# A change to a kernel

A Trainium2 kernel in Tile. Each change is traced through the code before it is run; then its result is given, and at the end why.

## The inputs

From the reference program:

~~~python
D_MODEL = 2048
BATCH = 1
SEQ = 256
DEPTH = 2
HEAD_DIM = 128
ROPE_THETA = 10000.0
BLOCK_Q = 128
EPS = 1e-6
NEG_INF = -1e30
A_HEADS = 8
A_KV_HEADS = 2
IDX_HEADS = 16
IDX_DIM = 128
IDX_TOPK = 256
CONV_CH = 1024
CONV_WIDTH = 31
C_HEADS = 8
N_BRANCH = 3
A_WIDTH = A_HEADS * HEAD_DIM
A_KV_WIDTH = A_KV_HEADS * HEAD_DIM
C_WIDTH = C_HEADS * HEAD_DIM
SPLITS = (A_WIDTH, A_KV_WIDTH, A_KV_WIDTH, A_WIDTH,
          IDX_HEADS * IDX_DIM, IDX_DIM, IDX_HEADS,
          2 * CONV_CH, CONV_CH,
          C_WIDTH, C_WIDTH, C_WIDTH, C_WIDTH,
          N_BRANCH * D_MODEL)
IN_WIDTH = sum(SPLITS)
kernel_name = "hybrid_dsa_conformer_stickbreak_block"
_drawn_inputs = setup_inputs
def setup_inputs(seed: int = 0) -> dict:
    key = jax.random.key(seed)
    ks = jax.random.split(key, 14)
    f32 = jnp.float32
    nrm = lambda k, shape, scale: jax.random.normal(k, shape, f32) * scale
    return {
        "x": nrm(ks[0], (BATCH, SEQ, D_MODEL), 1.0),
        "norm_w": 1.0 + nrm(ks[1], (DEPTH, D_MODEL), 0.02),
        "w_in": nrm(ks[2], (DEPTH, D_MODEL, IN_WIDTH), D_MODEL ** -0.5),
        "conv_w": nrm(ks[3], (DEPTH, CONV_WIDTH, 1, CONV_CH), CONV_WIDTH ** -0.5),
        "conv_b": nrm(ks[4], (DEPTH, CONV_CH), 0.01),
        "conv_ln_w": 1.0 + nrm(ks[5], (DEPTH, CONV_CH), 0.02),
        "conv_ln_b": nrm(ks[6], (DEPTH, CONV_CH), 0.01),
        "w_a_out": nrm(ks[7], (DEPTH, A_WIDTH, D_MODEL), A_WIDTH ** -0.5),
        "w_b_out": nrm(ks[8], (DEPTH, CONV_CH, D_MODEL), CONV_CH ** -0.5),
        "w_c_out": nrm(ks[9], (DEPTH, C_WIDTH, D_MODEL), C_WIDTH ** -0.5),
        "w_out": nrm(ks[10], (DEPTH, D_MODEL, D_MODEL), (2.0 * D_MODEL) ** -0.5),
        "final_norm_w": 1.0 + nrm(ks[11], (D_MODEL,), 0.02),
    }
def setup_inputs(seed=0):
    import zlib
    import numpy as np
    out = dict(_drawn_inputs(seed))
    spreads = {}
    factors = {'norm_w': 4.499, 'conv_b': 8.0, 'conv_ln_w': 8.0, 'conv_ln_b': 8.0, 'final_norm_w': 2.91}
    for name, (base, spread) in spreads.items():
        noise = np.random.default_rng([zlib.crc32(name.encode()), seed]).standard_normal(out[name].shape)
        drawn = base * np.exp(spread * noise) if base else spread * noise
        out[name] = __import__('jax').numpy.asarray(drawn.astype(out[name].dtype))
    for name, factor in factors.items():
        out[name] = (out[name] * factor).astype(out[name].dtype)
    return out
~~~

## The kernel

This version passes the check below. Parts that the changes do not touch are left out, as marked.

~~~python
from contextlib import ExitStack, nullcontext
from functools import partial
import concourse.bass as bass
import concourse.tile as tile
from concourse import mybir
from concourse._compat import with_exitstack
F32 = mybir.dt.float32
F32R = mybir.dt.float32r
U16 = mybir.dt.uint16
AF = mybir.ActivationFunctionType
ALU = mybir.AluOpType
AX = mybir.AxisListType
P = 128
S = 256
NT = S // P
D = 2048
KD = D // P
CW = 1024
KC = CW // P
DEPTH = 2
NH = 8
NIH = 16
TOPK = 64
TAPS = 31
PRE = 2
EV, EV2 = (3,), (5,)
URGENT = 10 ** 6
EPS = 1e-6
NEG = -1e30
TAKEN = -3e38
RATES = (1.6, 1.05, 1.95)
LEAD = 2
TURN = (4, 4)
FAST = ((0, 0), (0, 1))
SCALE = float(128 ** -0.5)
WI_SCALE = float(16 ** -0.5 * 128 ** -0.5)
O_QA, O_KA, O_VA, O_ZA = 0, 1024, 1280, 1536
O_QI, O_KI, O_WI = 2560, 4608, 4736
O_UA, O_UG, O_ZB = 4752, 5776, 6800
O_QC, O_KC, O_VC, O_ZC, O_G = 7824, 8848, 9872, 10896, 11920
P_CW, P_CB, P_LW, P_LB, P_END = 0, 248, 256, 264, 272
C_NW, C_ID, C_ONE, C_CB, C_SM, C_UP, C_MEAN, C_COS, C_SIN, C_PR = (
    0, 32, 160, 288, 544, 672, 800, 928, 1184, 1440)
C_END = C_PR + DEPTH * P_END
@with_exitstack
def trunk(ctx: ExitStack, tc: tile.TileContext, x, xt, w_in, w_a, w_b, w_c, w_out,
          fnw, consts, out):
    nc = tc.nc
    cp = ctx.enter_context(tc.tile_pool(name="consts", bufs=1))
    wp = ctx.enter_context(tc.tile_pool(name="weights", bufs=1))
    sp = ctx.enter_context(tc.tile_pool(name="slots", bufs=1))
    tp = ctx.enter_context(tc.tile_pool(name="temps", bufs=1))
    dp = ctx.enter_context(tc.tile_pool(name="scratch", bufs=1, space=bass.MemoryType.DRAM))
    ap = ctx.enter_context(tc.tile_pool(name="acc", bufs=2, space=bass.MemoryType.PSUM))
    mp = ctx.enter_context(tc.tile_pool(name="mm", bufs=2, space=bass.MemoryType.PSUM))
    cst = cp.tile([P, C_END], F32, name="cst")
    xin = x.rearrange("(t p) d -> p t d", p=P)
    first = [None]
    def queued():
        return tc.issue_after(first[0].ins) if first[0] is not None else nullcontext()
    idle = tp.tile([P, P], F32, tag="dg", bufs=1, name="idle")
    nc.vector.memset(idle, 0.0)
    eps = cp.tile([P, 1], F32, name="eps")
# ... lines 64 to 68 left out
    upper_r, ones_r = (cp.tile([P, P], F32R, name=n) for n in ("upper_r", "ones_r"))
    def heads(a, n):
        return a.unsqueeze(1).to_broadcast([a.shape[0], n, a.shape[-1]])
    smask2 = heads(cst[:, C_SM:C_SM + P], 2)
    cos2 = heads(cst[:, C_COS:C_COS + S], 2)
    sin2 = heads(cst[:, C_SIN:C_SIN + S], 2)
    uid = [0]
    def nm(s):
        uid[0] += 1
        return f"{s}_{uid[0]}"
    def slot(dt=F32):
        return sp.tile([P, KC, S], dt, tag="s8", bufs=12, name=nm("s8"))
    def big():
        return [slot(), slot()]
    def at(b, k):
        return b[k // KC][:, k % KC, :]
    def parts(n, own=()):
        own = list(own)
        return own + [slot(F32R).rearrange("p (k w) t -> p k w t", w=2) for _ in range(n // 4 - len(own))]
    def part(b, i, k, n=1, ts=slice(0, S)):
        return b[k // 4][:, k % 4:k % 4 + n, i, ts]
    def hi(b, k, n=1, ts=slice(0, S)):
        return part(b, 0, k, n, ts)
    def lo(b, k, n=1, ts=slice(0, S)):
        return part(b, 1, k, n, ts)
    def split_at(b, k, n, src, ts=slice(0, S)):
        split(hi(b, k, n, ts), lo(b, k, n, ts), src)
    def mm_tile():
        return mp.tile([P, 1024], F32, tag="mm", name=nm("mm"))
    def acc_tile():
        return ap.tile([P, 2, 512], F32, tag="acc", name=nm("acc"))
    def t4(dt=F32):
        return tp.tile([P, 1024], dt, tag="t4", bufs=6, name=nm("t4"))
    def ev():
        return tp.tile([P, 512], F32, tag="ev", bufs=3, name=nm("ev"))
    def small(w=16, bufs=8):
        return tp.tile([P, w], F32, tag=f"sm{w}", bufs=bufs, name=nm("sm"))
    waiting = []
    count = [0]
    stages = []
    def advance(e):
        try:
            e[1] = count[0] + next(e[0])
        except StopIteration:
            (stages if e in stages else turns).remove(e)
    turns = []
    def background(mm):
        for e in turns + stages[:2]:
            if e[1] <= count[0]:
                with tc.issue_after(mm.ins):
                    advance(e)
                break
    def settle():
        while turns:
            advance(turns[0])
    def words():
        return tp.tile([P, 2048], U16, tag="t4", bufs=6, name=nm("t4"))
    def turn_in(src, dst, then=None):
        own = words()
        rows = own.rearrange("p (t w d) -> p t w d", t=NT, w=2)
        s16 = src.bitcast(U16).rearrange("p t (d w) -> p t d w", w=2)
        with tc.high_priority():
            for i in range(2):
                nc.scalar.copy(rows[:, :, i, :], s16[:, :, :, i])
        def steps():
            yield TURN[0]
            cols = words()
            for t in range(NT):
                nc.sync.dma_start(cols.rearrange("p (g t) -> p g t", g=8)[:, :, t * P:(t + 1) * P],
                                  own[:, t * 1024:(t + 1) * 1024], transpose=True)
            yield TURN[1]
            halves_ = cols.rearrange("p (w f t) -> p w f t", w=2, f=4)
            d16 = dst.bitcast(U16).rearrange("p f (t w) -> p f t w", w=2)
            nc.vector.tensor_copy(d16[:, :, :, 1], halves_[:, 1])
            nc.scalar.copy(d16[:, :, :, 0], halves_[:, 0])
            if then is not None:
                then()
        turns.append([steps(), count[0] + 0])
        advance(turns[-1])
    def start(gen):
        stages.append([gen, 0])
    def finish():
        while stages:
            advance(stages[0])
    hold = [False]
    def drain(after):
        if hold[0]:
            return
        while waiting and waiting[0][0] <= 0:
            with tc.issue_after(after.ins):
                for f in waiting.pop(0)[1]:
                    f()
            break
        for it in waiting:
            it[0] -= 1
    def flush():
        while waiting:
            for f in waiting.pop(0)[1]:
                f()
    newest = [None]
    landed = [None]
    def paced(dst, src):
        mark = small(1, 2)
        seen = nc.gpsimd.tensor_copy(mark, landed[0][:, 0, 0:1])
        with tc.issue_after(seen.ins):
            nc.gpsimd.dma_start(dst, src)
    def operands(shape):
        return tuple(wp.tile(shape, F32R, tag=t, bufs=3, name=nm(t)) for t in ("wh", "wl"))
    def load_unit(w, k0, kn, segs, dst=None):
        n = sum(c for _, c in segs)
        raw = wp.tile([P, kn, n], F32, tag="raw", bufs=6, name=nm("raw"))
        landed[0] = raw
        if dst is None:
            dst = operands([P, kn, n])
        count[0] += 1
        with tc.high_priority():
            o = 0
            for c0, c in segs:
                src = w[k0 * P:(k0 + kn) * P, c0:c0 + c].rearrange("(k p) c -> p k c", p=P)
                if count[0] == 2:
                    nc.scalar.dma_start(raw[:, :, o:o + c], src)
                else:
                    with queued():
                        dma = nc.sync.dma_start(raw[:, :, o:o + c], src)
                    if count[0] <= 9:
                        first[0] = dma
                o += c
            if count[0] == 9:
                with queued():
                    first[0] = nc.sync.dma_start(cst[:, C_ID:], consts[:, C_ID:])
        return (raw, *dst)
    def high(u):
        with tc.high_priority():
            nc.scalar.copy(u[1], u[0])
    def low(u):
        with tc.high_priority():
            sub = nc.vector.tensor_sub(u[2], u[0], u[1].bitcast(F32))
        drain(sub)
    def unit(*args, **kw):
        u = load_unit(*args, **kw)
        high(u)
        low(u)
        return u[1:]
    def mult(o, lhsT, rhs, start, stop):
        newest[0] = nc.tensor.matmul(o, lhsT, rhs, start=start, stop=stop, skip_group_check=True)
        return newest[0]
    def chunk_T(w, c0, n, act, nk, t0=0):
        acc = acc_tile()
        nf = n // P
        nt = S - t0
        ku = min(8, 1024 // n)
        for k0 in range(0, nk, ku):
            wh, wl = unit(w, k0, ku, [(c0, n)])
            for k in range(ku):
                both = act[(k0 + k) // 4][:, (k0 + k) % 4, :, t0:]
                for f in range(nf):
                    mult(acc[:, f, :2 * nt].rearrange("p (w t) -> p w t", w=2), wh[:, k, f * P:(f + 1) * P],
                         both, k0 + k == 0, False)
            for k in range(ku):
                for f in range(nf):
                    mm = mult(acc[:, f, :nt], wl[:, k, f * P:(f + 1) * P], hi(act, k0 + k)[:, 0, t0:],
                              False, k0 + k == nk - 1)
            background(mm)
        return acc[:, :nf, :2 * nt]
    def total(acc, dst):
        with tc.high_priority():
            nt = acc.shape[2] // 2
            nc.scalar.copy(dst, acc[:, :, nt:])
            nc.vector.tensor_add(dst, acc[:, :, :nt], dst)
    def summed(acc):
        nf = acc.shape[1]
        v = ev()[:, :nf * acc.shape[2] // 2]
        v3 = v.rearrange("p (f t) -> p f t", f=nf)
        total(acc, v3)
        return v, v3
# ... lines 244 to 260 left out
    def token_products(accs, n, w_, act, k0, ku, nk, ts):
        for i, j in ((0, 0), (1, 0), (0, 1)):
            for t, acc in zip(ts, accs):
                for k in range(ku):
                    a = part(act, i, k0 + k, 1, slice(t * P, (t + 1) * P))[:, 0, :]
                    mm = mult(acc[:, :n], a, w_[j][:, k, :], k0 + k == 0 and i == 0 and j == 0,
                              k0 + k == nk - 1 and j == 1)
        return mm
    def chunk_steps(w, segs, act, nk, ku=2):
        acc = acc_tile()
        n = sum(c for _, c in segs)
        accs = [acc[:, t, :] for t in range(NT)]
        for k0 in range(0, nk, ku):
            background(token_products(accs, n, unit(w, k0, ku, segs), act, k0, ku, nk, range(NT)))
            yield
        return accs
    def chunk_W(w, c0, act):
        acc = acc_tile()
        for k0 in range(0, KD, 2):
            background(token_products([acc[:, t, :] for t in range(NT)], 512, unit(w, k0, 2, [(c0, 512)]), act, k0, 2, KD,
                                      range(NT)))
        return acc
    def chunk_N(*args, **kw):
        steps = chunk_steps(*args, **kw)
        while True:
            try:
                next(steps)
            except StopIteration as e:
                return e.value
    def rsqrt_mean(ssum, n, buf=None):
        w_ = ssum.shape[-1]
        if buf is None:
            buf = small(8)[:, :4 * w_]
        if not isinstance(buf, tuple):
            buf = tuple(buf[:, i * w_:(i + 1) * w_] for i in range(4))
        r, m, a, b = buf
        with tc.high_priority(offset=URGENT):
            nc.scalar.activation(r, ssum, AF.Sqrt, scale=1.0 / n, bias=eps)
            nc.vector.tensor_scalar(m, ssum, 1.0 / n, EPS, op0=ALU.mult, op1=ALU.add)
# ... lines 300 to 304 left out
    def warm_sqrt():
        d = small(1, 2)
        tc.keep_in_program_order(nc.scalar.activation(d, eps, AF.Sqrt))
    def diag_cols(r):
        dg = tp.tile([P, S], F32, tag="dg", bufs=1, name=nm("dg"))
        with tc.high_priority(offset=URGENT):
            for t in range(NT):
                nc.vector.tensor_scalar(dg[:, t * P:(t + 1) * P], ident, r[:, t:t + 1], None, op0=ALU.mult)
        return dg
    def split(h, l, src):
        nc.scalar.copy(h, src)
        nc.vector.tensor_sub(l, src, h.bitcast(F32))
    def pair(n):
        return tuple(tp.tile([P, n], F32R, tag=t, bufs=2, name=nm(t)) for t in ("ph", "pl"))
    def rope(acc, dst):
        a, a3 = summed(acc)
        nh, nt = a3.shape[1:]
        sw = ev()[:, :nh * nt]
        with tc.high_priority():
            nc.scalar.copy(sw[0:64, :], a[64:128, :])
            nc.scalar.copy(sw[64:128, :], a[0:64, :])
            s3 = sw.rearrange("p (h t) -> p h t", h=nh)
            nc.vector.tensor_mul(dst, a3, cos2[:, :nh, S - nt:])
            nc.vector.tensor_mul(s3, s3, sin2[:, :nh, S - nt:])
            nc.vector.tensor_add(dst, dst, s3)
    def sigmoid_of(a):
        sg = ev()
        with tc.high_priority():
            nc.scalar.activation(sg, a, AF.Sigmoid)
        return sg.rearrange("p (h t) -> p h t", h=2)
    def gate(c0, o, b, w, hx, park=None):
        for k in range(0, KC, 2):
            a, a3 = summed(chunk_T(w, c0 + k * P, 256, hx, KD))
            sg = sigmoid_of(a)
            with tc.high_priority():
                nc.vector.tensor_mul(a3, a3, sg)
                nc.vector.tensor_mul(a3, a3, o[:, k:k + 2, :])
                split_at(b, k, 2, a3)
            if park is not None:
                nc.gpsimd.dma_start(park[:, k:k + 2], part(b, slice(0, 2), k, 2))
    def taps(yT, cv, pr, c0, q):
        d = TAPS - 1 - q
        last = d == 0
        o = cv[:, c0:c0 + 4, :] if last else t4().rearrange("p (c t) -> p c t", c=4)
        for i in range(4):
            c = c0 + i
            wq = pr[:, P_CW + c * TAPS + q:P_CW + c * TAPS + q + 1]
            if last:
                nc.scalar.activation(o[:, i, :], yT[:, c, :], AF.Identity, scale=wq,
                                     bias=pr[:, P_CB + c:P_CB + c + 1])
            else:
                nc.scalar.activation(o[:, i, :S - d], yT[:, c, :S - d], AF.Copy, scale=wq)
        if not last:
            to = cv[:, c0:c0 + 4, d:]
            nc.vector.tensor_add(to, to, o[:, :, :S - d])
    def x_squares(xc, ssq, q, ts, offset=URGENT):
        n = xc[0].shape[-1]
        sq = ev()
        with tc.high_priority(offset=offset):
            for xt, t in zip(xc, ts):
                nc.scalar.activation(sq[:, :n], xt, AF.Square, accum_out=ssq[:, t, q:q + 1])
    def x_turn(xc, ps=None, k0=0, k1=4):
        if ps is None:
            ps = mm_tile().rearrange("p (k t) -> p k t", t=S)
        for kk in range(k0, k1):
            for i in range(NT):
                nc.tensor.transpose(ps[:, kk, i * P:(i + 1) * P], xc[:, i, kk * P:(kk + 1) * P], ident)
        return ps
    def x_parts(ps, xn, k, nw, n):
        xT, ux = xn
        xs = xT[k // KC][:, k % KC:k % KC + n, :]
        nc.vector.tensor_mul(xs, ps, nw[:, k:k + n].unsqueeze(2).to_broadcast([P, n, S]))
        split_at(ux, k, n, xs)
    def ssq_total(ssq):
        s = small(2)[:, :ssq.shape[1]]
        with tc.high_priority(offset=URGENT):
            nc.vector.reduce_sum(s, ssq, axis=AX.X)
        return s
    x1 = dp.tile([NT, P, D], F32, name="x1")
    parked = [dp.tile([P, KC, 2, S], F32R, name=f"parked{b}") for b in range(3)]
    gates = [dp.tile([NT, P, D], F32, name=f"gates{b}") for b in range(3)]
    xn = (big(), parts(KD))
    def load_x(k, eng=nc.sync):
        with tc.high_priority(offset=URGENT), queued() if eng is nc.sync else nullcontext():
            dma = eng.dma_start(xn[0][k // KC][:, k % KC:k % KC + 2, :], xt[:, k:k + 2, :])
        if eng is nc.sync:
            first[0] = dma
    load_x(0, nc.scalar)
    with tc.high_priority(offset=URGENT):
        nc.scalar.dma_start(cst[:, :C_ID], consts[:, :C_ID])
    warm_sqrt()
    ssq = None
    tail = None
    for layer in range(DEPTH):
        w = w_in[layer]
        nw = cst[:, C_NW + layer * KD:C_NW + (layer + 1) * KD]
        pr = cst[:, C_PR + layer * P_END:C_PR + (layer + 1) * P_END]
        hx = parts(KD)
        xT, ux = xn
        rb = tp.tile([P, S], F32, tag="rb", bufs=1, name=nm("rb"))
        seg = [[(O_UG, 512)], [(O_UA, 512)]]
        with tc.manual_schedule(engines={nc.vector.engine}), ExitStack() as order:
            def scale_x(i):
                k = i * 2
                xs = xT[k // KC][:, k % KC:k % KC + 2, :]
                if layer:
                    nc.vector.tensor_mul(xs, xs, heads(rb, 2))
                else:
                    for j in range(2):
                        nc.vector.scalar_tensor_tensor(xs[:, j, :], xs[:, j, :], nw[:, k + j:k + j + 1], rb,
                                                       op0=ALU.mult, op1=ALU.mult)
                nc.scalar.copy(hi(hx, k, 2), xs)
            def low_x(i):
                k = i * 2
                xs = xT[k // KC][:, k % KC:k % KC + 2, :]
                nc.vector.tensor_sub(lo(hx, k, 2), xs, hi(hx, k, 2).bitcast(F32))
            def spread(v):
                rps = mm_tile()
                with tc.high_priority(offset=URGENT), tc.issue_after(newest[0].ins):
                    nc.tensor.matmul(rps[:, :S], ones, v, start=True, stop=True)
                if layer:
                    nc.scalar.copy(rb, rps[:, :S])
                else:
                    work = t4()
                    rsqrt_mean(rps[:, :S], D, (rb, *(work[:, i * S:(i + 1) * S] for i in range(3))))
# ... lines 430 to 450 left out
            def load(n=1):
                for _ in range(n):
                    if todo:
                        loaded.append(load_unit(w, *todo.pop(0)))
            def convert(n=1):
                for _ in range(n):
                    if loaded:
                        u = loaded.pop(0)
                        high(u)
                        low(u)
                        ready.append(u)
            def advance_units(k0):
                load()
                convert()
                return next_unit(k0), None
            def next_unit(k0):
                _, wh, wl = ready.pop(0)
                return [(k0 + k, (wh[:, k, :], wl[:, k, :])) for k in range(wh.shape[1])]
            state = {}
            def x_high(k):
                for j in range(k, k + 2):
                    nc.scalar.activation(hi(ux, j)[:, 0, :], xT[j // KC][:, j % KC, :], AF.Copy, scale=nw[:, j:j + 1])
            def x_low(k):
                for j in range(k, k + 2):
                    nc.vector.scalar_tensor_tensor(lo(ux, j)[:, 0, :], xT[j // KC][:, j % KC, :], nw[:, j:j + 1],
                                                   hi(ux, j)[:, 0, :].bitcast(F32), op0=ALU.mult, op1=ALU.subtract)
# ... lines 477 to 490 left out
            def step(k):
                x_high(k)
                high(loaded[0])
                x_low(k)
                low(loaded[0])
                ready.append(loaded.pop(0))
                for q in {4: (0,), 6: (2, 4), 8: (6,), 10: (8,), 12: (10, 12), 14: (14,)}.get(k, ()):
                    x_square(q)
            def start_0(k0):
                if k0 == 0:
# ... lines 501 to 506 left out
                    for _ in range(7):
                        nc.tensor.matmul(ps[:, :P], idle, idle, start=True, stop=True)
                    nc.vector.tensor_copy(loaded[0][1], loaded[0][0])
                    x_high(0)
# ... lines 511 to 516 left out
                    def between():
                        step(2)
                        load_x(6)
                        load()
                    return next_unit(0) + next_unit(1), between
                if k0 < 14:
# ... lines 523 to 525 left out
                    load()
                    return next_unit(k0), None
                state["dg"] = state["sq2"][:, :S]
                nc.vector.tensor_reduce(state["dg"], state["sq"].rearrange("p (k t) -> p t k", t=S), op=ALU.add,
                                        axis=AX.X)
                return advance_units(k0)
            def start_1(k0):
                if k0 == 2:
                    x_parts(x_turn(tail), xn, 12, nw, 4)
                if k0 == 14:
                    state["dg"] = diag_cols(rsqrt_mean(ssq_total(ssq), D))
                return advance_units(k0)
            if layer == 0:
                todo[0:1] = [(0, 1, seg[0]), (1, 1, seg[0])]
                order.enter_context(tc.manual_schedule(engines={nc.scalar.engine, nc.tensor.engine}))
            else:
                load(PRE)
                convert(PRE)
            ga = chunk_first(ux, (start_0, start_1)[layer])
            order.close()
            ua = chunk_first(ux, follow)
        with tc.high_priority():
            scale_x(KD // 2 - 1)
            low_x(KD // 2 - 2)
            low_x(KD // 2 - 1)
        if layer == 0:
            for d, v in ((upper_r, upper), (ones_r, ones)):
                nc.vector.tensor_copy(d, v)
        yT, cv = slot(), slot()
        for j in range(2):
            for i in range(2):
                c0 = j * 4 + i * 2
                dst = yT[:, c0:c0 + 2, :]
                if j == 0:
                    with tc.high_priority():
                        nc.vector.tensor_mul(dst, ua[i], sgs[i].rearrange("p (h t) -> p h t", h=2))
                else:
                    sg = sigmoid_of(summed(chunk_T(w, O_UG + c0 * P, 256, hx, KD))[0])
                    a = summed(chunk_T(w, O_UA + c0 * P, 256, hx, KD))[1]
                    with tc.high_priority():
                        nc.vector.tensor_mul(dst, a, sg)
            for q in reversed(range(TAPS)):
                waiting.append([4, [partial(taps, yT, cv, pr, j * 4, q)]])
                if q % 4 == 0:
                    waiting.append([4, []])
        qcT = slot()
        for h in range(0, NH, 4):
            q4 = qcT[:, h:h + 4, :]
            turn_in(chunk_W(w, O_QC + h * P, hx), q4, partial(nc.scalar.mul, q4, q4, SCALE))
        kcT, vc = slot(), slot()
        for h in range(0, NH, 4):
            turn_in(chunk_W(w, O_KC + h * P, hx), kcT[:, h:h + 4, :])
        vcr = vc.rearrange("p a b -> p (a b)").rearrange("p (t f) -> p t f", t=NT)
        for j in range(2):
            a = chunk_N(w, [(O_VC + j * 512, 512)], hx, KD)
            for t in range(NT):
                with tc.high_priority():
                    nc.scalar.copy(vcr[:, t, j * 512:(j + 1) * 512], a[t])
        def diag(b):
            return (b[:, :512].rearrange("p (h t) -> p h t", h=2)[:, :, 0:P],
                    b[:, 512:768].rearrange("p (h t) -> p h t", h=2))
        def stick(h0, qcT=qcT, kcT=kcT, vcr=vcr, diag=diag):
            ps = mm_tile()
            for q in range(2):
                nc.tensor.matmul(ps[:, q * S:(q + 1) * S], kcT[:, h0 + q, 0:P], qcT[:, h0 + q, :],
                                 start=True, stop=True)
            for q in range(2):
                nc.tensor.matmul(ps[:, 512 + q * P:512 + (q + 1) * P], kcT[:, h0 + q, P:S],
                                 qcT[:, h0 + q, P:S], start=True, stop=True)
            nk, lb = t4(), t4()
            ab = nc.scalar.activation(nk[:, :768], ps[:, :768], AF.Abs)
            with tc.issue_after(ab.ins):
# ... lines 598 to 607 left out
            split(*pr_, nk[:, :768])
            yield 10
            pc = mm_tile()
            for i, v in enumerate(pr_):
                nc.tensor.matmul(pc[:, :512], upper_r, v[:, :512], start=i == 0, stop=False)
            for i, v in enumerate(pr_):
                nc.tensor.matmul(pc[:, :512].rearrange("p (h t) -> p h t", h=2)[:, :, P:S], ones_r,
                                 v[:, 512:768].rearrange("p (h t) -> p h t", h=2), start=False, stop=i == 1)
            for i, v in enumerate(pr_):
                nc.tensor.matmul(pc[:, 512:768], upper_r, v[:, 512:768], start=i == 0, stop=i == 1)
            nc.vector.tensor_sub(lb[:, :768], lb[:, :768], pc[:, :768])
            nc.scalar.activation(lb[:, :768], lb[:, :768], AF.Exp)
            for d in diag(lb):
                nc.vector.tensor_mul(d, d, smask2)
            yield 5
            po = mm_tile()
            for q in range(2):
                vs_ = slice((h0 + q) * P, (h0 + q + 1) * P)
                nc.tensor.matmul(po[:, q * S:(q + 1) * S], vcr[:, 0, vs_], lb[:, q * S:(q + 1) * S],
                                 start=True, stop=False)
                nc.tensor.matmul(po[:, q * S + P:(q + 1) * S], vcr[:, 1, vs_],
                                 lb[:, 512 + q * P:512 + (q + 1) * P], start=False, stop=True)
            nc.scalar.copy(qcT[:, h0:h0 + 2, :], po[:, :512].rearrange("p (h t) -> p h t", h=2))
        settle()
        for h0 in range(0, NH, 2):
            start(stick(h0))
        hold[0] = True
        kk_ = t4()
        kaT = kk_[:, :2 * S].rearrange("p (c t) -> p c t", c=2)
        kiT = kk_[:, 2 * S:3 * S].rearrange("p (c t) -> p c t", c=1)
        rope(chunk_T(w, O_KI, P, hx, KD), kiT)
        va_ = t4(F32R).rearrange("p (i t d) -> p i t d", i=2, t=NT)
        va = [va_[:, i] for i in range(2)]
        wi = small(NT * NIH, 2).rearrange("p (t h) -> p t h", t=NT)
        a = chunk_N(w, [(O_VA, 256), (O_WI, NIH)], hx, KD)
        for t in range(NT):
            with tc.high_priority():
                split(va[0][:, t, :], va[1][:, t, :], a[t][:, :256])
                nc.scalar.mul(wi[:, t, :], a[t][:, 256:256 + NIH], WI_SCALE)
        rope(chunk_T(w, O_KA, 256, hx, KD), kaT)
        qaT = slot()
        for h in range(0, NH, 2):
            rope(chunk_T(w, O_QA + h * P, 256, hx, KD), qaT[:, h:h + 2, :])
        finish()
        qiT = big()
        for b in qiT:
            nc.gpsimd.memset(b[:, :, :TOPK], 0.0)
        for h in range(0, NIH, 2):
            rope(chunk_T(w, O_QI + h * P, 256, hx, KD, TOPK), qiT[h // KC][:, h % KC:h % KC + 2, TOPK:])
        hold[0] = False
        bias = {}
        def index(t, qiT=qiT, kiT=kiT, wi=wi, bias=bias):
            n = (t + 1) * P
            cb = cst[:, C_CB + S - n:C_CB + S]
            sc = tp.tile([P, S], F32, tag="sc", bufs=2, name=nm("sc"))
            bs = tp.tile([P, S], F32, tag="bias", bufs=2, name=nm("bias"))
            for g in range(NIH // 4):
                ps = mm_tile()
                for q in range(4):
                    hd = g * 4 + q
                    nc.tensor.matmul(ps[:, q * n:(q + 1) * n], at(qiT, hd)[:, t * P:(t + 1) * P],
                                     kiT[:, 0, :n], start=True, stop=True)
                rl = t4()
                nc.scalar.activation(rl[:, :4 * n], ps[:, :4 * n], AF.Relu)
                for q in range(4):
                    hd = g * 4 + q
                    nc.vector.scalar_tensor_tensor(sc[:, :n], rl[:, q * n:(q + 1) * n], wi[:, t, hd:hd + 1],
                                                   cb if hd == 0 else sc[:, :n], op0=ALU.mult, op1=ALU.add)
                yield 2
            for _ in range(TOPK // 8):
                m8 = small(8)
# ... lines 679 to 685 left out
        def early(b, j):
            a = chunk_N(w, [(O_G + b * D + j * 512, 512)], hx, KD)
            sg_ = t4().rearrange("p (t d) -> p t d", t=NT)
            with tc.high_priority():
                for t in range(NT):
                    nc.scalar.activation(sg_[:, t, :], a[t], AF.Sigmoid)
            nc.gpsimd.dma_start(gates[b][:, :, j * 512:(j + 1) * 512].rearrange("t p d -> p t d"), sg_)
        for j in range(0, 2):
            early(1, j)
        finish()
        def attend(t, c, qaT=qaT, kaT=kaT, va=va, bias=bias):
            n = (t + 1) * P
            ts_ = slice(t * P, (t + 1) * P)
            ps = mm_tile()
            for q in range(4):
                nc.tensor.matmul(ps[:, q * n:(q + 1) * n], qaT[:, c * 4 + q, ts_], kaT[:, c, :n],
                                 start=True, stop=True)
            lg = t4()
            l3 = lg[:, :4 * n].rearrange("p (h s) -> p h s", h=4)
            nc.vector.scalar_tensor_tensor(l3, ps[:, :4 * n].rearrange("p (h s) -> p h s", h=4), SCALE,
                                           heads(bias[t][:, :n], 4), op0=ALU.mult, op1=ALU.add)
            mx, sm = small(4), small(4)
            nc.vector.tensor_reduce(mx, l3, op=ALU.max, axis=AX.X, negate=True)
            for q in range(4):
                nc.scalar.activation(l3[:, q, :], l3[:, q, :], AF.Exp, bias=mx[:, q:q + 1],
                                     accum_out=sm[:, q:q + 1])
            nc.vector.reciprocal(sm, sm)
            nc.vector.tensor_mul(l3, l3, sm.unsqueeze(2).to_broadcast([P, 4, n]))
            yield 5
            pst = mm_tile()
            for s in range(t + 1):
# ... lines 717 to 720 left out
            split(ph[:, :4 * n], pl[:, :4 * n], pst[:, :4 * n])
            yield 3
            po = mm_tile()
            for s in range(t + 1):
                for i, (u, v) in enumerate(((va[0], ph), (va[0], pl), (va[1], ph))):
                    nc.tensor.matmul(po[:, :512], u[:, s, c * P:(c + 1) * P], v[:, s * 512:(s + 1) * 512],
                                     start=s == 0 and i == 0, stop=s == t and i == 2)
            nc.scalar.copy(qaT[:, c * 4:c * 4 + 4, ts_], po[:, :512].rearrange("p (h t) -> p h t", h=4))
        for t in range(NT):
            for c in range(2):
                start(attend(t, c))
        for j in range(2, 4):
            early(1, j)
        finish()
        flush()
        def conv_norm(cv=cv, pr=pr):
            work = t4()
            def fold(w_, first, second):
                w4 = w_.rearrange("p (c t) -> p c t", c=4)
                nc.vector.tensor_add(w4, first, second)
                nc.vector.tensor_add(w_[:, :512], w_[:, :512], w_[:, 512:])
                nc.vector.tensor_add(w_[:, :S], w_[:, :S], w_[:, S:2 * S])
                return w_[:, :S]
            s1 = fold(work, cv[:, :4, :], cv[:, 4:, :])
            yield 3
            ps = mm_tile()
            nc.tensor.matmul(ps[:, :S], mean_w, s1, start=True, stop=True)
            sq = [t4().rearrange("p (c t) -> p c t", c=4) for _ in range(2)]
            for i in range(2):
                cs = cv[:, i * 4:i * 4 + 4, :]
                nc.vector.tensor_sub(cs, cs, heads(ps[:, :S], 4))
                nc.scalar.activation(sq[i], cs, AF.Square)
            s2 = fold(work, *sq)
            yield 6
            vs = mm_tile()
            nc.tensor.matmul(vs[:, :S], mean_w, s2, start=True, stop=True)
            r = rsqrt_mean(vs[:, :S], 1, t4())
            for i in range(2):
                cs = cv[:, i * 4:i * 4 + 4, :]
                nc.vector.tensor_mul(cs, cs, heads(r, 4))
                sg = t4()
                for c in range(4):
                    cc = i * 4 + c
                    lw, lb = pr[:, P_LW + cc:P_LW + cc + 1], pr[:, P_LB + cc:P_LB + cc + 1]
                    nc.scalar.activation(sg[:, c * S:(c + 1) * S], cs[:, c, :], AF.Sigmoid, bias=lb, scale=lw)
                    nc.vector.tensor_scalar(cs[:, c, :], cs[:, c, :], lw, lb, op0=ALU.mult, op1=ALU.add)
                nc.vector.tensor_mul(cs, cs, sg.rearrange("p (c t) -> p c t", c=4))
        start(conv_norm())
        gc = parts(KC)
        gate(O_ZC, qcT, gc, w, hx, parked[2])
        ga = parts(KC)
        gate(O_ZA, qaT, ga, w, hx, parked[0])
        finish()
        gb = parts(KC)
        fast = FAST
        mix = [slot(F32R).rearrange("p a b -> p (a b)").rearrange("p (k i t) -> p k i t", k=KC, i=2)
               for _ in range(4)]
        def mixtures():
            for h in range(2):
                f = []
                for u in range(2):
                    v = t4().rearrange("p (k t) -> p k t", k=4)
                    nc.vector.tensor_add(v, hx[2 * u + h][:, :, 0, :].bitcast(F32), hx[2 * u + h][:, :, 1, :].bitcast(F32))
                    f.append(v)
                (a11, a21), (a12, a22) = ((v[:, :, :P], v[:, :, P:]) for v in f)
                m1, m2 = (t4().rearrange("p (n k t) -> p n k t", n=2, k=4) for _ in range(2))
                yield 1
                for n, (o, x_, y_, op) in enumerate((
                        (m1[:, 0], a21, a22, ALU.subtract), (m1[:, 1], m1[:, 0], a11, ALU.subtract),
                        (m2[:, 0], a12, m1[:, 1], ALU.add), (m2[:, 1], a11, a21, ALU.subtract))):
                    nc.vector.tensor_tensor(o, x_, y_, op=op)
                    split(mix[n][:, 4 * h:4 * h + 4, 0, :], mix[n][:, 4 * h:4 * h + 4, 1, :], o)
                    yield 1
        start(mixtures())
        gate(O_ZB, cv, gb, w, hx)
        mg = [v.rearrange("p a b -> p (a b)").rearrange("p (j t d) -> p j t d", j=2, t=NT) for v in big()]
        def turn(j, mg=mg):
            yield 1
            ps = mm_tile().rearrange("p (k t) -> p k t", t=S)
            for kk in range(4):
                for t in range(NT):
                    nc.tensor.transpose(ps[:, kk, t * P:(t + 1) * P], mg[j // 2][:, j % 2, t, kk * P:(kk + 1) * P],
                                        ident)
            mx[j], = parts(4)
            with tc.high_priority():
                split_at(mx, j * 4, 4, ps)
        mx = [None] * 4
        back = []
        def unpark(b):
            g = parts(KC)
            back.extend(partial(paced, g[k // 4][:, k % 4], parked[b][:, k]) for k in range(KC))
            return g
        kind = [0]
        def combine(gate_of=None):
            gx = gb
            for n, b in enumerate((1, 2, 0)):
                if n == 1:
                    gx = unpark(b)
                if n == 2:
                    gx = ahead
                for j in range(4):
                    if n == 1 and j == 3:
                        ahead = unpark(0)
                    if b == 1 or (b, j // 2) in fast:
                        sg_ = t4().rearrange("p (t d) -> p t d", t=NT)
                        nc.gpsimd.dma_start(sg_, gates[b][:, :, j * 512:(j + 1) * 512].rearrange("t p d -> p t d"))
                        sg = [sg_[:, t, :] for t in range(NT)]
                    else:
                        kind[0] = 2
                        g = yield from chunk_steps(w, [(O_G + b * D + j * 512, 512)], hx, KD)
                        sg = [ev() for _ in range(NT)]
                        with tc.high_priority():
                            for t in range(NT):
                                nc.scalar.activation(sg[t], g[t], AF.Sigmoid)
                    kind[0] = min(n, 1)
                    y = yield from chunk_steps((w_a, w_b, w_c)[b][layer], [(j * 512, 512)], gx, KC)
                    with tc.high_priority():
                        for t in range(NT):
                            dst = mg[j // 2][:, j % 2, t, :]
                            if n == 0:
                                nc.vector.tensor_mul(dst, y[t], sg[t])
                            else:
                                nc.vector.tensor_mul(sg[t], y[t], sg[t])
                                nc.vector.tensor_add(dst, dst, sg[t])
                    if n == 2:
                        start(turn(j))
        def mixed(n):
            return lambda i, k: mix[n][:, k, i, :]
        def plain(t, k0):
            return lambda i, k: part(hx, i, k0 + k, 1, slice(t * P, (t + 1) * P))[:, 0, :]
        def product(o, act, u, w_):
            for n, (i, j) in enumerate(((0, 0), (1, 0), (0, 1))):
                for k in range(2):
                    mult(o, act(i, 2 * u + k), w_[j][:, k, :], u == 0 and n == 0 and k == 0, u == 3 and n == 2 and k == 1)
        def summands(a_, b_, op=ALU.add, dst=None):
            o = t4().rearrange("p (k c) -> p k c", k=2) if dst is None else dst
            with tc.high_priority():
                nc.vector.tensor_tensor(o, a_, b_, op=op)
            return o
        def halves(src):
            u = (src, *operands([P, 2, 512]))
            high(u)
            low(u)
            return u[1:]
        def strassen(b, jj):
            c0 = O_G + b * D + jj * 1024
            kept = []
            pa, pb = mm_tile(), mm_tile()
            o1, o5, o6, o7 = pa[:, :512], pa[:, 512:], pb[:, :512], pb[:, 512:]
            for u in range(4):
                def block(k0, c):
                    return load_unit(w, k0 + 2 * u, 2, [(c0 + c, 512)], dst=(None, None))[0]
                b11, b12 = block(0, 0), block(0, 512)
                product(o1, plain(0, 0), u, halves(b11))
                s5 = summands(b11, b12)
                yield 1
                product(o5, mixed(0), u, halves(s5))
                yield 2
                b22 = block(KC, 512)
                s6 = tp.tile([P, 1024], F32, tag=("ph", "pl")[u % 2], bufs=2, name=nm("s6")).rearrange(
                    "p (k c) -> p k c", k=2)
                summands(s5, b22, dst=s6)
                kept.append(s6)
                product(o6, mixed(1), u, halves(s6))
                s7 = summands(b12, b22)
                yield 2
                product(o7, mixed(3), u, halves(s7))
                yield 2
            res = [t4().rearrange("p (t d) -> p t d", t=NT) for _ in range(2)]
            c11, c21, c12, c22 = (r[:, t, :] for r in res for t in range(NT))
            with tc.high_priority():
                nc.scalar.copy(c11, o1)
                nc.vector.tensor_add(c21, o6, c11)
# ... lines 894 to 923 left out
        for _ in plainly:
# ... lines 925 to 945 left out
        def residual(c0, n):
            xc = t4()[:, :NT * n].rearrange("p (t d) -> p t d", t=NT)
            if layer == 0:
                nc.sync.dma_start(xc, xin[:, :, c0:c0 + n])
            else:
                nc.sync.dma_start(xc, x1[:, :, c0:c0 + n].rearrange("t p d -> p t d"))
            return xc
# ... lines 953 to 967 left out
        def store_x(xc, c0):
            if not last:
                n = xc.shape[-1]
                nc.scalar.dma_start(x1[:, :, c0:c0 + n].rearrange("t p d -> p t d"), xc)
# ... lines 972 to 979 left out
        c0, n = 1536, 256
# ... lines 981 to 983 left out
        c0, n = D - S, S
# ... lines 985 to 1021 left out
def kernel(x, norm_w, w_in, conv_w, conv_b, conv_ln_w, conv_ln_b, w_a_out, w_b_out, w_c_out, w_out,
# ... lines 1023 to 1026 left out
    def col(a, k):
        return np.asarray(a).reshape(DEPTH, k, P).transpose(2, 0, 1)
# ... lines 1029 to 1037 left out
    for name, a in ins.items():
        a = np.ascontiguousarray(a)
        arrays[f"in_{name}_dram"] = a
        args.append(nc.dram_tensor(f"in_{name}_dram", a.shape, mybir.dt.from_np(a.dtype), kind="ExternalInput").ap())
    args.append(nc.dram_tensor("out_0_dram", (S, D), F32, kind="ExternalOutput").ap())
# ... lines 1043 to 1047 left out
~~~

## The check

Each version is built for the chip and then run in the instruction-level simulator with its race detector on. The run must end, and the outputs must be finite and agree with the reference within bounds. A version can fail by a data race, a semaphore race, a deadlock, NaN or inf, wrong values, a read of memory that it has not written, or a refusal by the build. The simulator fills memory that was never written with NaN and refuses most reads of bytes that still belong to an earlier tile. Tile gives a tile its slot at its first write; tiles of one tag take their slots in the order in which the code first writes them, while other ready work may be reordered; a deadlock over slots is found when the kernel is built. The race detector takes semaphore waits and drains, with what follows from them, as order. Queue order serves between TensorE's matmuls and transposes, except in the row-tile case below; on another engine it does not order a compute instruction's write after an earlier compute instruction's read, whatever the distance. It also counts as data races, when nothing orders them, two engines on one PSUM bank and 32-partition quadrant, reads included; two matmuls from different row tiles of one tiling mode into one bank and quadrant; and two Pool instructions in which different Q7 cores both read or both write the same 16 partitions, the cores being counted from each operand's start partition. A wait on an engine's compute instruction covers its earlier compute instructions. Most reads of SBUF or PSUM bytes last written under another tensor's name are refused, padding included.

## Change 1, to the kernel above

~~~diff
--- before.py
+++ after.py
@@ -28,8 +28,8 @@
 EPS = 1e-6
 NEG = -1e30
 TAKEN = -3e38
-RATES = (1.6, 1.05, 1.95)
-LEAD = 2
+RATES = (1.75, 1.15, 2.1)
+LEAD = 17
 TURN = (4, 4)
 FAST = ((0, 0), (0, 1))
 SCALE = float(128 ** -0.5)
@@ -121,10 +121,13 @@
     def settle():
         while turns:
             advance(turns[0])
-    def words():
-        return tp.tile([P, 2048], U16, tag="t4", bufs=6, name=nm("t4"))
-    def turn_in(src, dst, then=None):
-        own = words()
+    def words(slots):
+        if slots:
+            both = sp.tile([P, 4096], U16, tag="s8", bufs=12, name=nm("s8"))
+            return both[:, :2048], both[:, 2048:]
+        return tuple(tp.tile([P, 2048], U16, tag="t4", bufs=6, name=nm("t4")) for _ in range(2))
+    def turn_in(src, dst, then=None, slots=True):
+        own, cols = words(slots)
         rows = own.rearrange("p (t w d) -> p t w d", t=NT, w=2)
         s16 = src.bitcast(U16).rearrange("p t (d w) -> p t d w", w=2)
         with tc.high_priority():
@@ -132,16 +135,18 @@
                 nc.scalar.copy(rows[:, :, i, :], s16[:, :, :, i])
         def steps():
             yield TURN[0]
-            cols = words()
             for t in range(NT):
                 nc.sync.dma_start(cols.rearrange("p (g t) -> p g t", g=8)[:, :, t * P:(t + 1) * P],
                                   own[:, t * 1024:(t + 1) * 1024], transpose=True)
             yield TURN[1]
             halves_ = cols.rearrange("p (w f t) -> p w f t", w=2, f=4)
-            d16 = dst.bitcast(U16).rearrange("p f (t w) -> p f t w", w=2)
+            into = own.bitcast(F32).rearrange("p (f t) -> p f t", f=4) if dst is None else dst
+            d16 = into.bitcast(U16).rearrange("p f (t w) -> p f t w", w=2)
             nc.vector.tensor_copy(d16[:, :, :, 1], halves_[:, 1])
             nc.scalar.copy(d16[:, :, :, 0], halves_[:, 0])
-            if then is not None:
+            if dst is None:
+                then(into, cols.bitcast(F32).rearrange("p (f t) -> p f t", f=4))
+            elif then is not None:
                 then()
         turns.append([steps(), count[0] + 0])
         advance(turns[-1])
@@ -332,16 +337,17 @@
         with tc.high_priority():
             nc.scalar.activation(sg, a, AF.Sigmoid)
         return sg.rearrange("p (h t) -> p h t", h=2)
-    def gate(c0, o, b, w, hx, park=None):
-        for k in range(0, KC, 2):
-            a, a3 = summed(chunk_T(w, c0 + k * P, 256, hx, KD))
-            sg = sigmoid_of(a)
-            with tc.high_priority():
-                nc.vector.tensor_mul(a3, a3, sg)
-                nc.vector.tensor_mul(a3, a3, o[:, k:k + 2, :])
-                split_at(b, k, 2, a3)
+    def gate(c0, o, b, w, hx, park=None, slots=True):
+        def gated(k, z, v):
+            nc.scalar.activation(v, z, AF.Sigmoid)
+            nc.vector.tensor_mul(z, v, z)
+            nc.vector.tensor_mul(z, z, o[:, k:k + 4, :])
+            split_at(b, k, 4, z)
             if park is not None:
-                nc.gpsimd.dma_start(park[:, k:k + 2], part(b, slice(0, 2), k, 2))
+                for i in range(k, k + 4, 2):
+                    nc.gpsimd.dma_start(park[:, i:i + 2], part(b, slice(0, 2), i, 2))
+        for k in range(0, KC, 4):
+            turn_in(chunk_W(w, c0 + k * P, hx), None, partial(gated, k), slots)
     def taps(yT, cv, pr, c0, q):
         d = TAPS - 1 - q
         last = d == 0
@@ -553,17 +559,20 @@
                 nc.vector.tensor_copy(d, v)
         yT, cv = slot(), slot()
         for j in range(2):
-            for i in range(2):
-                c0 = j * 4 + i * 2
-                dst = yT[:, c0:c0 + 2, :]
-                if j == 0:
+            if j == 0:
+                for i in range(2):
                     with tc.high_priority():
-                        nc.vector.tensor_mul(dst, ua[i], sgs[i].rearrange("p (h t) -> p h t", h=2))
-                else:
-                    sg = sigmoid_of(summed(chunk_T(w, O_UG + c0 * P, 256, hx, KD))[0])
-                    a = summed(chunk_T(w, O_UA + c0 * P, 256, hx, KD))[1]
-                    with tc.high_priority():
-                        nc.vector.tensor_mul(dst, a, sg)
+                        nc.vector.tensor_mul(yT[:, i * 2:i * 2 + 2, :], ua[i], sgs[i].rearrange("p (h t) -> p h t", h=2))
+            else:
+                u = t4().rearrange("p (t d) -> p t d", t=NT)
+                g = chunk_W(w, O_UG + 512, hx)
+                with tc.high_priority():
+                    nc.scalar.activation(u, g, AF.Sigmoid)
+                a = chunk_W(w, O_UA + 512, hx)
+                with tc.high_priority():
+                    nc.vector.tensor_mul(u, a, u)
+                turn_in(u, yT[:, 4:, :])
+                del g, a
             for q in reversed(range(TAPS)):
                 waiting.append([4, [partial(taps, yT, cv, pr, j * 4, q)]])
                 if q % 4 == 0:
@@ -646,8 +655,17 @@
                 nc.scalar.mul(wi[:, t, :], a[t][:, 256:256 + NIH], WI_SCALE)
         rope(chunk_T(w, O_KA, 256, hx, KD), kaT)
         qaT = slot()
-        for h in range(0, NH, 2):
-            rope(chunk_T(w, O_QA + h * P, 256, hx, KD), qaT[:, h:h + 2, :])
+        def spin(q4):
+            for h in range(0, 4, 2):
+                a3 = q4[:, h:h + 2, :]
+                s3 = ev().rearrange("p (h t) -> p h t", h=2)
+                nc.scalar.copy(s3[0:64], a3[64:128])
+                nc.scalar.copy(s3[64:128], a3[0:64])
+                nc.vector.tensor_mul(a3, a3, cos2)
+                nc.vector.tensor_mul(s3, s3, sin2)
+                nc.vector.tensor_add(a3, a3, s3)
+        for h in range(0, NH, 4):
+            turn_in(chunk_W(w, O_QA + h * P, hx), qaT[:, h:h + 4, :], partial(spin, qaT[:, h:h + 4, :]))
         finish()
         qiT = big()
         for b in qiT:
@@ -771,6 +789,7 @@
         ga = parts(KC)
         gate(O_ZA, qaT, ga, w, hx, parked[0])
         finish()
+        settle()
         gb = parts(KC)
         fast = FAST
         mix = [slot(F32R).rearrange("p a b -> p (a b)").rearrange("p (k i t) -> p k i t", k=KC, i=2)
@@ -792,7 +811,7 @@
                     split(mix[n][:, 4 * h:4 * h + 4, 0, :], mix[n][:, 4 * h:4 * h + 4, 1, :], o)
                     yield 1
         start(mixtures())
-        gate(O_ZB, cv, gb, w, hx)
+        gate(O_ZB, cv, gb, w, hx, slots=False)
         mg = [v.rearrange("p a b -> p (a b)").rearrange("p (j t d) -> p j t d", j=2, t=NT) for v in big()]
         def turn(j, mg=mg):
             yield 1
@@ -813,6 +832,15 @@
         kind = [0]
         def combine(gate_of=None):
             gx = gb
+            kind[0] = 2
+            g = yield from chunk_steps(w, [(O_G + 2 * D, 512)], hx, KD)
+            sg_ = t4().rearrange("p (t d) -> p t d", t=NT)
+            with tc.high_priority():
+                for t in range(NT):
+                    nc.scalar.activation(sg_[:, t, :], g[t], AF.Sigmoid)
+            nc.gpsimd.dma_start(gates[2][:, :, :512].rearrange("t p d -> p t d"), sg_)
+            settle()
+            finish()
             for n, b in enumerate((1, 2, 0)):
                 if n == 1:
                     gx = unpark(b)
@@ -821,7 +849,7 @@
                 for j in range(4):
                     if n == 1 and j == 3:
                         ahead = unpark(0)
-                    if b == 1 or (b, j // 2) in fast:
+                    if b == 1 or (b, j) == (2, 0) or (b, j // 2) in fast:
                         sg_ = t4().rearrange("p (t d) -> p t d", t=NT)
                         nc.gpsimd.dma_start(sg_, gates[b][:, :, j * 512:(j + 1) * 512].rearrange("t p d -> p t d"))
                         sg = [sg_[:, t, :] for t in range(NT)]
~~~

### Trace

1. Hunks in order.
- RATES and LEAD change: pacing numbers for the interleave of `combine` and `strassen`.
- `words(slots)` returns two U16 halves of one `s8` tile, or two `t4` tiles.
- `turn_in`: `cols` is taken up front; `dst is None` turns into `own` and passes `cols` as scratch.
- `gate`: `chunk_W` plus a turn per 512 columns, in place of `chunk_T`.
- `yT[:, 4:]` is produced through a `t4` tile `u` and a turn.
- `qaT` comes through turns with `spin`.
- `settle()` follows the ZA gate; the ZB gate uses `slots=False`.
- `combine` first computes gate (2,0) into `gates[2]`, then settles and finishes, and later reads it back.

2. Size and shapes of `words`. `[P, 4096]` U16 is 8192 bytes; `slot()` is 8·256·4 = 8192 bytes, so tag `s8` does not grow. `own` is elements 0 to 2047 and `cols` 2048 to 4095, starting at byte 4096, which meets the 32-byte alignment of a DMA transpose. `rows` is (2, 2, 512) = 2048. Both transposes stay on `nc.sync`, one stream. The Trainium skill's DMA page says two transposing streams corrupt each other; only one exists here.

3. `dst is None`: are bytes overwritten too soon? `own` is read by two transposes, then `nc.vector.tensor_copy(d16[:, :, :, 1], halves_[:, 1])` and the scalar copy write it. Those copies read `cols`, which the transposes write, so they follow both transposes; the write after read on `own` is covered. Then `nc.scalar.activation(v, z, AF.Sigmoid)` overwrites `cols`: it reads `z`, written by both copies, so both copies have finished reading `cols`. Every U16 of `z` is written: odd by VectorE, even by ScalarE. All views belong to one tile, or two `t4` tiles, so names agree.

4. Arithmetic of `gated`. `z` becomes v·z, then times `o[:, k:k + 4, :]`, then `split_at(b, k, 4, z)`. k=0 fills `b[0]`, k=4 fills `b[1]`; `hi(b, 4, 4)` is `b[1][:, 0:4, 0]`. Old value: a·sigmoid(a)·o, the same. The parks for k=4 use i=4 and 6, reading `b[1][:, 0:2]` and `[:, 2:4]`, both written. `token_products` forms the same three products as `chunk_T`, so precision is kept.

5. `yT[:, 4:]`: could taps read it before the turn writes it? After j=0, `waiting` holds 31 taps and 8 empty entries (q = 28, 24, …, 0), 39 in all. The UG and UA chunks make 8 + 8 = 16 `low` calls. Entries start at 4; drains 1 to 4 only decrement, drains 5 to 16 pop 12. So 27 j=0 entries remain ahead of the first j=1 tap. The turn moves at 4 and 8 units into the QC chunk. The first j=1 tap is popped about 28 units on, in the KC chunks. The writes come first in code order, so Tile sees them as a read after write.

6. `u`: sigmoid of PSUM `g` goes to SBUF, then `tensor_mul(u, a, u)` has one PSUM input, which VectorE allows. `g` and `a` use the two `acc` buffers. `u` is [P, 2, 512] F32, and its U16 view matches the `(d w)` rearrangement.

7. `spin`: for h = 0 and 2, `a3` is [P, 2, 256], `s3` the same, `cos2` and `sin2` also [P, 2, 256]. The half swaps read before `tensor_mul(a3, a3, cos2)` overwrites; these are different engines on tracked tiles. It equals `rope` with nt = 256. The second `qaT` turn is still pending at `finish()`, since `finish` only drains `stages`. Does anything read it early? The QI loop has 8·4 = 32 units with `background`, and turns are tried first, so the turn is done at units 4 and 8, long before `attend`.

8. `s8` slots, 12 in all, in code order.
- QA: hx 4, yT, cv, qcT, kcT, vc = 9; words 10; qaT 11; the next words would be 12, and the first words have ended at unit 8.
- QI: kcT and vc end at `finish()`; hx 4, yT, cv, qcT, qaT, words, qiT 2 = 11.
- ZC and ZA: hx 4, cv, qcT, qaT, gc 2, words 2 at most = 11; gc ends with its park DMA and qcT with the second `gated`, making room for ga.
- ZB: after `settle()`, hx 4, cv, mix 4, gb 2 = 11.
- `mg` would be 13 with cv alive. The `settle()` inside `combine` comes before the first `mg` write, and the last turn, which reads cv, has already ended within the prefix chunk's 8 units, so 12.

9. `t4`, 6 buffers, in ZB. `mixtures` keeps at most 4 (two `f`, `m1`, `m2`). It takes eight steps in the first chunk and ends by unit 3 of the second, while `cols` is first written at unit 4. Four plus `own` is 5. In `combine`, `sg_` with the last `own` and `cols` is 3. `strassen` could add its own tiles if started early, but the combine prefix is 8 steps against LEAD 17; how LEAD is used is left out, though its size fits a wait past the prefix.

10. `gates[2][:, :, :512]` is written from `sg_`, both halves, and read when n=1, j=0 through `(b, j) == (2, 0)`. Columns O_G + 2·D match b=2, j=0. It is one DRAM tile, written then read under one name, so Tile tracks it. Layer 1 rewrites after layer 0's read, tracked too. `kind[0] = 2` is set as for other gate chunks.

11. Pacing: does `strassen` still emit `gates[0]` before n=2 reads it? Plain steps before n=2: old 16 + 48 = 64; new 8 + 16 + 4 + 36 = 64. If rates are credits per step after the lead, the old sum is 14·1.6 + 16·1.05 + 32·1.95 = 101.6, and the new one 7·1.75 + 16·1.15 + 24·2.1 = 81.05. The budget may shrink by a fifth. Too little would mean an unwritten DRAM read or, as `ahead` also needs slots held by `mix`, a slot cycle. The rest of `strassen` and the pacing loop are left out, so the need is not computable and the verdict does not rest on it.

12. Weighing. No printed line shows a fault. The riskiest new access is the mg slot beside cv, closed by the last turn's end in `combine` ahead of the n loop; close behind is `yT[:, 4:]` before its taps, closed by the 27 queued entries. The pacing budget stays as the main unseen risk, with deadlock or an unwritten read as its form. The forecast is that the version will pass.

Verdict before the run: it passes the check (chance of passing: 71 in 100).

### Result

The version read memory that it had not written, or went out of bounds.

~~~text
RuntimeError: Attempt to read data for sbuf tensor s8_1103_6457 (id: 1037) accessed memory that's potentially conflicting with
  - s8_893_5430 (line 80, id: 836)
~~~

## Trying a fix

The message says that a read of `s8_1103` met bytes last under `s8_893`, a tile from `slot()`. In `combine`, `gx = unpark(b)` only takes names and appends eight `paced` loads to `back`, which the left-out loop likely issues as steps pass. Before the change, branch 2 with j=0 first ran a gate chunk of KD/2 = 8 steps, time for eight loads. The new condition `(b, j) == (2, 0)` reads the stored gate instead, so the product over `gx` follows at once and its first unit reads `gx` before the loads are in the code. By the name count `s8_893` is likely of `gb`. A repair must put the loads ahead of that product. Queueing them during n=0 would want slots while hx, mix, gb and mg hold all 12, so they belong right after `unpark(b)`. `ahead` still has 8 + 4 steps.

~~~diff
--- before.py
+++ after.py
@@ -845,4 +845,6 @@
                 if n == 1:
                     gx = unpark(b)
+                    while back:
+                        back.pop(0)()
                 if n == 2:
                     gx = ahead
~~~

All eight loads of `parked[2]` now precede every read of `gx` in code order, so Tile orders them. They come after the last read of `gb`, whose two slots they can take, and the Pool queue waits only on earlier work. The remaining risk is a second fault behind this one: `ahead` needs slots that `mix` holds, and the new RATES and LEAD may leave `strassen` unfinished by then. The version will probably pass. Chance of passing: 80 in 100.

The patched version passed the check.

The patched version passed, which bears out that loads of `gx` had come too late in the code: each must come ahead of the unit that reads it; it was not run on a chip. How the left-out loop pops `back` remains a guess. The patch cures the fault and keeps the stored gate. It gives up the spreading of these loads over steps: all eight copies now follow the same `landed[0]`. Popping two before each unit over `gx` would order them too.

## Why change 1 failed

The deciding rule, that a tile must be written before it is read, is the check's. The code's emission order decides it: nothing printed between `unpark(b)` and the first `token_products` over `gx` runs an entry of `back`.

In the passing kernel, j=0 at n=1 computed its gate first: KD/2 = 8 yielding steps between queueing and the first read. That distance alone protected the read, as far as the printed lines show.

On a chip (not run) the matmuls would presumably take stale SBUF bytes, so the values would probably be wrong too.

The trace in hindsight. Step 10 went wrong. It noted that `gates[2]` is "read when n=1, j=0" and checked only the DRAM tile. It did not ask what the removed gate chunk had covered: the loading of `gx`. Step 11 counted fewer steps at n=1, yet never set them against `unpark`, which only appends to `back`. Its concern with `ahead` was slots and `strassen`, not when the copies are issued. `gx = unpark(b)`, the DRAM branch and `chunk_steps` are all printed, and reading them in order raises the question.

Step 12's "No printed line shows a fault" is therefore false, and the access it ranks riskiest is the wrong one. The pacing fear of step 11 is not borne out: the patched version leaves `RATES` and `LEAD` as the change set them, and it passes. Step 11's counts (64 and 64) and sums (101.6 and 81.05, under its assumption) recount correctly.

To carry over. When a change removes steps from a generator whose loads are queued for later steps, count the yields left between the queueing call and the first read of that tile; with none, or with too few for the loads that the read needs, the read is emitted before its write.
